# A change to a kernel

A Trainium2 kernel in raw Bass. Each change is traced through the code before it is run; then its result is given, and at the end why.

## The inputs

From the reference program:

~~~python
D_MODEL = 1024
BATCH = 1
SEQ = 256
DEPTH = 2
A_HEADS = 4
A_DK = 64
A_DV = 64
B_HEADS = 8
B_GROUPS = 2
B_HPG = B_HEADS // B_GROUPS
B_DH = 64
C_HEADS = 4
C_DH = 64
MIX_WIDTH = A_HEADS * A_DV + B_HEADS * B_DH + C_HEADS * C_DH
D_FF = 4 * D_MODEL
ROPE_THETA = 500000.0
ROT_DIM = B_DH // 4
EPS = 1e-6
NEG_BIG = -1e30
POS_BIG = 1e30
TINY = 1e-30
HGRN_CHUNK = 64
CMP_BLOCK = 32
CMP_STRIDE = 16
CMP_HIDDEN = 128
SEL_BLOCK = 64
SEL_TOPK = 16
WINDOW = 512
NSA_QBLOCK = 64
FOX_QBLOCK = 128
IN_SPLIT = (
    A_HEADS * A_DK, A_HEADS * A_DK, A_HEADS * A_DV, A_HEADS * A_DV,
    B_HEADS * B_DH,
    B_GROUPS * B_DH, B_GROUPS * B_DH,
    B_GROUPS * B_DH, B_GROUPS * B_DH,
    B_GROUPS * B_DH, B_GROUPS * B_DH,
    3 * B_HEADS,
    C_HEADS * C_DH, C_HEADS * C_DH, C_HEADS * C_DH, C_HEADS,
)
IN_WIDTH = sum(IN_SPLIT)
CTX_LEN = 256
GRID_W = 64
HALF = 0.5
D_FF_2 = 2816
N_ADA = 9
CONV_CH = 384
CONV_K = 31
N_HEADS = 8
Q_LORA = 384
KV_LORA = 256
QK_NOPE = 64
def setup_inputs(seed=0):
    out = dict(first_inputs(seed))
    for name, value in second_inputs(seed + 1).items():
        if name != "x":
            out[name + "_2"] = value
    return out
def setup_inputs(seed=0):
    import zlib
    import numpy as np
    out = dict(_drawn_inputs(seed))
    spreads = {}
    factors = {'norm1_g': 2.701,
     'hgrn_lb_logits': 4.128,
     'hgrn_onorm_g': 7.458,
     'nsa_qn_g': 8.0,
     'nsa_kn_g': 8.0,
     'nsa_cmp_pos': 8.0,
     'fox_qn_g': 8.0,
     'fox_kn_g': 8.0,
     'fox_fb': 54.104,
     'ctx_2': 8.0,
     'c_ctx_2': 3.484,
     'b_ada_2': 5.036,
     'g_ffn1_2': 8.0,
     'g_mix_2': 8.0,
     'b_dw_2': 63.257,
     'ln_g_conv_2': 64.0,
     'ln_b_conv_2': 64.0,
     'b_pw_conv_2': 50.68,
     'g_qnorm_2': 8.0,
     'w_uq_2': 4.855,
     'g_kvnorm_2': 8.0,
     'b_fourier_2': 57.067,
     'b_bgate_2': 41.358,
     'g_ffn2_2': 8.0,
     'g_final_2': 7.745}
    for name, (base, spread) in spreads.items():
        noise = np.random.default_rng([zlib.crc32(name.encode()), seed]).standard_normal(out[name].shape)
        drawn = base * np.exp(spread * noise) if base else spread * noise
        out[name] = jnp.asarray(drawn.astype(out[name].dtype))
    for name, factor in factors.items():
        out[name] = (out[name] * factor).astype(out[name].dtype)
    return out
~~~

## The kernel

This version passes the check below. Parts that the changes do not touch are left out, as marked.

~~~python
from contextlib import ExitStack
import itertools
import numpy as np
import concourse.bass as bass
from concourse import mybir
F32 = mybir.dt.float32
U32 = mybir.dt.uint32
F32R = mybir.dt.float32r
BF16 = mybir.dt.bfloat16
ALU = mybir.AluOpType
ACT = mybir.ActivationFunctionType
AX_X = mybir.AxisListType.X
P = 128
D = 1024
KT = D // P
T = 256
TT = T // P
DEPTH = 2
# ... lines 19 to 21 left out
DH = 64
# ... lines 23 to 25 left out
N_CMP = 15
# ... lines 27 to 29 left out
FF1 = 4 * D // P
FF2 = 22
# ... lines 32 to 37 left out
ROPE = 32
# ... lines 39 to 41 left out
COL_GROUP = 32
COL_GROUPS = 4
class Product:
    def __init__(self, chunk, group, n, tiles, split, split0, own, early, shift):
        self.early, self.shift = early, shift
        self.chunk, self.group, self.n, self.tiles, self.cpg = chunk, group, n, tiles, len(tiles)
        self.split, self.split0, self.own = split, split0, own
        self.both_early = (tiles[:2] == (8, 8) and split == (0, 1)) or (tiles == (8,) and split == (0,) and n > 10)
class Segment:
    def __init__(self, pattern, chunk, times, at):
        self.pattern, self.chunk, self.times, self.at = pattern, chunk, times, at
class Group:
    def __init__(self, m, at, i, per):
        self.m, self.at, self.i, self.per = m, at, i, per
# ... lines 56 to 59 left out
SLOTS = 4
SLOT_TILES = 8
# ... lines 62 to 73 left out
ADA_FROM = [0] + list(itertools.accumulate(ADA_QUADS))
# ... lines 75 to 78 left out
ALL_ROWS = 72 * DEPTH
ROWS_AT, ROW_STAGES = {}, (("ffn1", 0, FF2), ("ffn1_out", 0, KT), ("mrg_conv", 0, KT), ("mrg_four", 0, KT),
                           ("ffn2", 0, FF2), ("ffn2_out", 0, KT), ("ffn1", 1, FF2),
                           ("ffn1_out", 1, KT))
for name, l, n in ROW_STAGES:
    ROWS_AT[name, l] = sum(ADA_CHUNKS) + sum(x[2] for x in ROW_STAGES[:len(ROWS_AT)])
# ... lines 85 to 90 stand in the diff
def stream_plan():
    plan, chunk, group, split0 = {}, 0, 0, 0
    order = []
    for l in range(DEPTH):
        order += [("in_t", l, 18, (8,), (0,)), ("in_a", l, 7, (8, 8), ()), ("cmp", l, 1, (8,), ()),
                  ("ada", l, ADA_CHUNKS[l], (8,), ()), ("wo", l, 8, (8,), (0,)),
                  ("up", l, FF1, (8,), (0,)), ("down", l, 8, (8,) * 4, (0, 1, 2, 3))]
    for l in range(DEPTH):
        rows = (8,) if l == 0 else ()
        order += [("ffn1", l, FF2, (8, 8, 8), (0, 1)), ("ffn1_out", l, 8, (8, 8, 6, 8), (0, 1, 2)),
                  ("conv_in", l, CT, (8, 8), (0, 1)), ("lat_in", l, 10, (8,), (0,)),
                  ("uq", l, Q_TILES, (3,), ()), ("uk", l, QH // 2, (2,), ()), ("uv", l, 1, (8,), ()),
                  ("mrg_conv", l, 8, (8, 3) + rows, (0,)), ("mrg_four", l, 8, (8, 4) + rows, (0,)),
                  ("mrg_mla", l, 8, (8, 4), (0,)),
                  ("mix_out", l, 8, (8,), (0,)), ("ffn2", l, FF2, (8, 8) + rows, (0, 1)),
                  ("ffn2_out", l, 8, (8, 8, 6) + rows, (0, 1, 2))]
    for name, l, n, tiles, split in order:
        own = {"in_a": 1, "ffn1": 2, "ffn1_out": 3, "ffn2": 2, "ffn2_out": 3, "mrg_conv": 2,
               "mrg_four": 2}.get(name, len(tiles))
        early, shift = AHEAD.get((name, l), AHEAD.get(name, (1, 0)))
        plan[name, l] = Product(chunk, group, n, tiles, split, split0, own, early, shift)
        chunk += n * len(tiles)
# ... lines 113 to 119 left out
def segments():
    out, seen, pos = [], {}, 0
    for lin in PLAN.values():
        pattern = lin.tiles if len(set(lin.tiles)) > 1 else lin.tiles[:1]
        times = lin.n * lin.cpg // len(pattern)
# ... lines 125 to 140 left out
    at, out = 0, {}
# ... lines 142 to 223 left out
        for name, (at, n) in at_of.items():
# ... lines 225 to 229 left out
def pack_params(a):
    rows = {}
# ... lines 232 to 258 left out
        for name, (at, n) in at_of.items():
# ... lines 260 to 263 left out
def tiles(w):
# ... lines 265 to 273 left out
def pack_stream(a):
# ... lines 275 to 298 left out
    rows = np.concatenate([a["w_ada_2"][l].T.reshape(72, P, 8, P) for l in range(DEPTH)], 0)
# ... lines 300 to 356 left out
class Semaphores:
    def __init__(self, sem):
# ... lines 359 to 452 left out
        self.w_hi = sem("w_hi")
        self.w_lo = sem("w_lo")
        self.norm_value = sem("norm_value")
        self.norm_hi = sem("norm_hi")
        self.hid_lo = sem("hid_lo")
        self.split_normed = sem("split_normed")
        self.consts1 = sem("consts1")
        self.mix_hi = sem("mix_hi")
        self.mix_lo = sem("mix_lo")
        self.mrg_lo = sem("mrg_lo")
        self.branch_w = sem("branch_w")
        self.source_hi = sem("source_hi")
# ... lines 465 to 470 stand in the diff
        def sb(name, shape, dt=F32):
            at = free[0]
            free[0] += -(-4 * int(np.prod(shape[1:])) // 32) * 32
            assert free[0] <= nc.sbuf_usable_end, name
            return nc.alloc_sbuf_tensor_at(name, shape, dt, offset=at)
        def sem(name):
            return stack.enter_context(nc.semaphore(name))
        ring_at = free[0]
        ring = [sb(f"ring{n}", [P, SLOT_TILES * P]) for n in range(SLOTS)]
        w_lo = [nc.alloc_sbuf_tensor_at(f"w_lo{n}", [P, SLOT_TILES * P], F32R, offset=ring_at + 4 * SLOT_TILES * P * n)
                for n in range(SLOTS)]
        w_hi = sb("w_hi", [P, SLOTS, SLOT_TILES * P], F32R)
# ... lines 483 to 493 stand in the diff
        hid_lo_b = nc.alloc_sbuf_tensor_at("hid_lo_b", [P, 2, 2 * T], F32R, offset=work_at + 4 * 2048)
        mrg_hi = nc.alloc_sbuf_tensor_at("mrg_hi", [P, KT, 2 * T], F32R, offset=hid_at + 4 * 10 * 2 * T)
        mrg_lo = nc.alloc_sbuf_tensor_at("mrg_lo", [P, KT, 2 * T], F32R, offset=work_at + 4 * 4096)
        means_r = nc.alloc_sbuf_tensor_at("means_r", [P, 2, 2 * T], F32R, offset=work_at + 4 * 3072)
        con0 = sb("con0", [P, CONST_SETS[0][1]])
        con12 = sb("con12", [P, max(CONST_SETS[1][1], CONST_SETS[2][1] + 2 * D)])
        crow = con12[:, CONST_SETS[2][1]:CONST_SETS[2][1] + 2 * D]
        par0 = sb("par0", [P, PARAM_SETS[0][1]])
        par12 = sb("par12", [P, max(PARAM_SETS[1][1], PARAM_SETS[2][1])])
        mods = sb("mods", [P, DEPTH, 2 * 72])
        conds = sb("conds", [P, D])
        small = sb("small", [P, 405])
        sb("masks", [P, P])
        masks_at = free[0] - 4 * P
        mask_parts = nc.alloc_sbuf_tensor_at("mask_parts", [P, 2, P], BF16, offset=masks_at)
        ident_b, causal_b = mask_parts[:, 0, :], mask_parts[:, 1, :]
        sq = work[:, 4096:8192].rearrange("p (m t) -> p m t", t=2 * T)
        bank = [stack.enter_context(nc.psum_tensor(f"bank{b}", [P, 512], F32)) for b in range(8)]
# ... lines 512 to 525 left out
        limit = sum(x.n * x.cpg for x in PLAN.values()) if 2 in blocks else PLAN["ffn1", 0].chunk
# ... lines 527 to 548 left out
        (sm_b, pr_b, pt_b, rstd, lnb, fa_b, _, vtok_b, sg, kc, sga, mix_b, ada_row) = carve(
# ... lines 550 to 572 left out
        tmp2 = sm_b.rearrange("p (u t) -> p u t", u=2)
        tmp3 = pr_b.rearrange("p (u t) -> p u t", u=2)
# ... lines 575 to 591 left out
        used = [sem(f"used{s}") for s in range(SLOTS)]
        drained = [sem(f"drained{p}") for p in range(2)]
        s = Semaphores(sem)
        def turns(eng, lin, tail=0):
# ... lines 596 to 623 left out
        def slot_of(lin, g, c):
            return (lin.chunk + g.at * lin.cpg + c) % SLOTS
        def turn_of(lin, g, c):
            return (lin.chunk + g.at * lin.cpg + c) // SLOTS + g.i * (g.per * lin.cpg // SLOTS)
        def wait_weights(pe, lin, g, c):
            pe.wait_ge(landed[slot_of(lin, g, c)], (turn_of(lin, g, c) + 1) * 16)
        def split_number(lin, g, j):
            return lin.split0 + g.at * len(lin.split) + j + g.i * (g.per * len(lin.split))
        def split_high(act, lin, g, j):
# ... lines 633 to 635 left out
            slot = slot_of(lin, at, c)
            wait_weights(act, lin, at, c)
            w = lin.tiles[c] * P
            act.activation(w_hi[:, slot, 0:w], ring[slot][:, 0:w], ACT.Copy).then_inc(s.w_hi, 1)
        def wait_last(eng, lin):
            chunk = lin.chunk + (lin.n - 1) * lin.cpg + lin.own - 1
            eng.wait_ge(used[chunk % SLOTS], chunk // SLOTS + 1)
        def second_of(lin):
            if len(lin.split) > 1:
                return Group(0, 0, 0, period(lin.cpg)), lin.split[1]
            return Group(1, 1, 0, period(lin.cpg)), lin.split[0]
        def early_splits(split, eng, lin):
            for j in range(1, lin.early):
                split(eng, lin, Group(0, 0, 0, period(lin.cpg)), j)
        def split_low(eng, lin, g, j):
# ... lines 651 to 653 left out
            slot = slot_of(lin, at, c)
            number = split_number(lin, g, j)
            eng.wait_ge(s.w_hi, number + 1)
            w = lin.tiles[c] * P
            eng.tensor_tensor(w_lo[slot][:, 0:w], ring[slot][:, 0:w], w_hi[:, slot, 0:w].bitcast(F32),
                              ALU.subtract).then_inc(s.w_lo, 1)
        def first_split(split, eng, lin):
            split(eng, lin, Group(0, 0, 0, period(lin.cpg)), 0)
        def splits_ahead(split, eng, lin, g, following=None):
            for j in range(1, len(lin.split) + 1):
                split_ahead(split, eng, lin, g, j, following)
        def split_ahead(split, eng, lin, g, j, following=None):
# ... lines 666 to 674 left out
            elif following is not None and (at == 0 or at == 1 and not following.both_early and following.shift):
                split(eng, following, Group(0, 0, 0, period(following.cpg)), at)
        def wait_split(pe, lin, g, c):
            pe.wait_ge(s.w_lo, split_number(lin, g, lin.split.index(c)) + 1)
        def split_product(pe, lin, g, c, dst, wait_part, x_hi, x_lo, start=True, stop=True, order=None, by_row=False):
            wait_split(pe, lin, g, c)
            slot = slot_of(lin, g, c)
            order = order or range(lin.tiles[c])
            def low_pass(k):
                if g.at == 0:
                    wait_part(0, k)
                pe.matmul(dst, w_lo[slot][:, k * P:(k + 1) * P], x_hi(k), start=(start and k == order[0]), stop=False)
            def high_passes(k):
                high = w_hi[:, slot, k * P:(k + 1) * P]
                pe.matmul(dst, high, x_hi(k), start=False, stop=False)
                if g.at == 0:
                    wait_part(1, k)
                return pe.matmul(dst, high, x_lo(k), start=False, stop=(stop and k == order[-1]))
            if by_row and g.at == 0:
                for k in order:
                    low_pass(k)
                    mm = high_passes(k)
            else:
                for k in order:
                    low_pass(k)
# ... lines 700 to 705 stand in the diff
            return lambda k: hn_lo[:, k, 0:w]
        def parity(lin, g):
            return (lin.group + g.at) % 2
        def wait_banks(pe, lin, g):
            before = (lin.group + g.at) // 2 + g.i * (g.per // 2)
            if not (isinstance(before, int) and before == 0):
                pe.wait_ge(drained[parity(lin, g)], before)
        def wait_products(eng, lin, g):
            c = lin.own - 1
            eng.wait_ge(used[slot_of(lin, g, c)], turn_of(lin, g, c) + 1)
        def wait_drained(eng, lin, m):
            n = lin.group + m
            eng.wait_ge(drained[n % 2], n // 2 + 1)
# ... lines 719 to 745 left out
        def ada_pe(pe, l, t):
            for m in ada_started(l, t):
                h = [m < 4 * n for n in ADA_FROM[1:]].index(True)
                q, c = m // 4 - ADA_FROM[h], m % 4
                slot, turn = ada_chunk(m)
# ... lines 751 to 754 left out
                pe.wait_ge(landed[slot], (turn + 1) * 16)
                if m == 0:
                    pe.wait_ge(s.csilu, 1)
                for i in range(2):
                    k = 2 * c + i
                    rows = slice(k % COL_GROUPS * COL_GROUP, (k % COL_GROUPS + 1) * COL_GROUP)
# ... lines 761 to 763 left out
                mm.then_inc(used[slot], 1)
        def ada_act(act, l, t):
            for h in ada_done(l, t - 1):
                slot, turn = ada_chunk(4 * ADA_FROM[h + 1] - 1)
                act.wait_ge(used[slot], turn + 1)
# ... lines 769 to 771 left out
        def ada_dve(dve, l, t):
            for h in ada_done(l, t - 3):
                dve.wait_ge(s.ada_t, h + 1)
                quads, n = slice(ADA_FROM[h], ADA_FROM[h + 1]), 2 * ADA_QUADS[h]
                to = flat_mods.rearrange("p (q j c) -> p j q c", j=4, c=2)[:, :, quads, :]
# ... lines 777 to 782 left out
        def row_dot(dve, lin, g, c, to):
            slot = slot_of(lin, g, c)
# ... lines 785 to 788 left out
            dve.scalar_tensor_tensor(out=ring[slot][:, :], in0=ring[slot][:, :], scalar=1.0, in1=crow[:, D:2 * D],
                                     op0=ALU.mult, op1=ALU.mult, accum_out=to[:, 1:2]).then_inc(used[slot], 1)
# ... lines 791 to 797 left out
        def row_bias(dve, first, last):
            dve.drain()
            to = flat_mods[:, 2 * first:2 * last].rearrange("p (m c) -> p m c", c=2)
# ... lines 801 to 821 left out
        def norm_act(act, n, lin=None, before=None):
# ... lines 823 to 829 left out
            for c in range(w // T):
# ... lines 831 to 834 left out
                act.activation(rstd[:, t], lnb[:, t], ACT.Exp, scale=-0.5).then_inc(s.rstd, 1)
            if n < 2 * DEPTH:
                for k in range(KT):
                    act.wait_ge(s.norm_value, values_before(n) + k + 1)
                    act.activation(hn_hi[:, k, 0:w], sq[:, k, 0:w], ACT.Copy).then_inc(s.norm_hi, 1)
            elif is_split(n):
                l, which = divmod(n - 2 * DEPTH, 3)
                for k in range(KT):
# ... lines 843 to 847 left out
                    last.then_inc(s.norm_hi, 1)
# ... lines 849 to 866 left out
        def norm_low(dve, n, k):
            w = norm_width(n)
            dve.wait_ge(s.norm_hi, KT * n + k + 1)
# ... lines 870 to 875 left out
            last.then_inc(s.split_normed, 1)
# ... lines 877 to 904 left out
        def unit_scores(pe, x):
# ... lines 906 to 908 left out
            if x.kind == "cmp":
                for h in range(QH):
                    rows = slice(h % 2 * DH, h % 2 * DH + DH)
# ... lines 912 to 915 left out
            for hh in range(2):
                rows = slice(hh * DH, hh * DH + DH)
# ... lines 918 to 1083 left out
        def hg_pe(pe, l, k):
            for n in ([0] if k == SLOT_DIAG else []) + hg_step_at(k, 2):
# ... lines 1086 to 1093 left out
                for kt in range(2):
                    for tt in range(1 if far else TT):
                        for hh in range(2):
                            rows = slice(hh * DH, hh * DH + DH)
# ... lines 1098 to 1104 left out
        def hg_out_pe(pe, l):
            pe.wait_ge(s.hg_sc, (l + 1) * HG_STEPS)
            for kt in range(2):
                for hh in range(2):
                    rows, c0 = slice(hh * DH, hh * DH + DH), 128 + (2 * kt + hh) * DH
# ... lines 1110 to 1144 left out
        def hg_grow_dve(dve, l, n):
            dve.drain()
            if n == FAR:
# ... lines 1148 to 1155 left out
                dve.tensor_tensor(e[:, :, 0, :], e[:, :, 0, :], end(1), ALU.add).then_inc(s.hg_g, 1)
# ... lines 1157 to 1230 left out
        MIX_PARTS = (slice(0, 2), slice(2, 6), slice(6, 8))
        def mix_part(k):
            return 1 if k < 2 else 2 if k < 6 else 3
        def mix_high(act, l, part):
            rows = MIX_PARTS[part]
            act.activation(hn_hi[:, rows, 0:T], mixt[:, rows, :], ACT.Copy).then_inc(s.mix_hi, 1)
        def mix_low(dve, l, part):
            rows = MIX_PARTS[part]
            dve.wait_ge(s.mix_hi, 3 * l + part + 1)
            dve.tensor_tensor(hn_lo[:, rows, 0:T], mixt[:, rows, :], hn_hi[:, rows, 0:T].bitcast(F32),
                              ALU.subtract).then_inc(s.mix_lo, 1)
        def input_product(pe, lin, g, c, dst, norm, w):
            def wait_part(part, k):
                if c == 0:
                    pe.wait_ge((s.norm_hi, s.split_normed)[part], KT * norm + k + 1)
            split_product(pe, lin, g, c, dst, wait_part, normed_hi(w), normed_lo(w))
        def first_pair(pe, lin, n, w):
            at = [(Group(0, 0, 0, period(lin.cpg)), 0), second_of(lin)]
# ... lines 1249 to 1255 left out
            slot = [slot_of(lin, *at[c]) for c in range(2)]
            for c in range(2):
                pe.wait_ge(s.w_lo, lin.split0 + c + 1)
            for k in range(KT):
                pe.wait_ge(s.norm_hi, KT * n + k + 1)
                for c in range(2):
                    pe.matmul(dst[c], w_lo[slot[c]][:, k * P:(k + 1) * P], hn_hi[:, k, 0:w],
                              start=(k == 0), stop=False)
                    pe.matmul(dst[c], w_hi[:, slot[c], k * P:(k + 1) * P], hn_hi[:, k, 0:w], start=False, stop=False)
            for c in range(2):
                for k in range(KT):
                    if c == 0:
                        pe.wait_ge(s.split_normed, KT * n + k + 1)
                    mm = pe.matmul(dst[c], w_hi[:, slot[c], k * P:(k + 1) * P], hn_lo[:, k, 0:w],
                                   start=False, stop=(k == KT - 1))
                mm.then_inc(used[slot[c]], 1)
# ... lines 1272 to 1280 left out
        def hid_low(row):
            return hid_lo_a[:, row, :] if row < FF2 - 2 else hid_lo_b[:, row - FF2 + 2, :]
        def hidden_product(pe, lin, g, before, w):
            for c in range(lin.own):
                row = 8 * c
                split_product(pe, lin, g, c, bank[2 * parity(lin, g)][:, 0:w],
                              lambda part, k: pe.wait_ge(s.hid_lo, before + row + k + 1),
                              lambda k: hid_hi[:, row + k, 0:w], lambda k: hid_low(row + k)[:, 0:w],
                              start=(c == 0), stop=(c == lin.own - 1))
        def up_pe(pe, l):
# ... lines 1291 to 1299 stand in the diff
            which, part = divmod(m, 4)
            slot = slot_of(lin, g, c)
            if part == 0:
                pe.wait_ge(s.blocks, 2 * l + which + 1)
                if l:
                    pe.wait_ge(s.ada_out, 2 * l)
            wait_weights(pe, lin, g, c)
            for i in range(8):
                rows = slice(i % COL_GROUPS * COL_GROUP, (i % COL_GROUPS + 1) * COL_GROUP)
                mm = pe.matmul(bank[1 + 2 * which][rows, 0:P], bc_wide[:, which, 8 * part + i, :],
                               ring[slot][:, i * P:(i + 1) * P],
                               start=(part == 0 and i < COL_GROUPS), stop=(part == 3 and i >= COL_GROUPS))
            mm.then_inc(used[slot], 1)
# ... lines 1313 to 1316 left out
        def block1_pe(pe, l):
# ... lines 1318 to 1320 left out
            for m in range(lin.n):
                g = Group(m, m, 0, period(1))
                wait_banks(pe, lin, g)
                split_product(pe, lin, g, 0, bank[2 * parity(lin, g)][:, 0:T],
                              lambda part, k: pe.wait_ge((s.norm_hi, s.split_normed)[part], KT * 2 * l + k + 1),
                              normed_hi(T), normed_lo(T), by_row=True)
# ... lines 1327 to 1332 left out
            for m in range(lin.n):
# ... lines 1334 to 1338 left out
                for tt in range(TT):
                    q = slice(tt * P, (tt + 1) * P)
                    for k in range(KT):
                        mm = pe.matmul(bank[2 * parity(lin, g)][:, q], sq[:, k, q],
                                       ring[slot_of(lin, g, 0)][:, k * P:(k + 1) * P],
                                       start=(k == 0), stop=(k == KT - 1))
                mm.then_inc(used[slot_of(lin, g, 0)], 1)
# ... lines 1346 to 1394 left out
            for m in range(lin.n):
                g = Group(m, m, 0, period(1))
                wait_banks(pe, lin, g)
                split_product(pe, lin, g, 0, bank[2 * parity(lin, g)][:, 0:T],
                              lambda part, k: pe.wait_ge((s.mix_hi, s.mix_lo)[part], 3 * l + mix_part(k)),
                              normed_hi(T), normed_lo(T))
            up_pe(pe, l)
            lin = PLAN["down", l]
# ... lines 1403 to 1412 stand in the diff
            act.activation(cmp_row[:, which, :], bank[1 + 2 * which][:, 0:P], ACT.Copy).then_inc(s.cmp_row, 1)
        def row_gain(n, m):
            return param(f"norm{n % 2 + 1}@{n // 2}")[:, m:m + 1]
        def row_columns(n):
            return slice(n % 2 * T, (n % 2 + 1) * T)
        def row_high(act, n, m):
            act.activation(hn_hi[:, m, row_columns(n)], res[:, m, 0:T], ACT.Identity,
                           scale=row_gain(n, m)).then_inc(s.norm_hi, 1)
        def row_square(act, l, m):
            if m >= 2:
                act.wait_ge(s.squares, squares_before(2 * l + 1) + m - 1)
            act.activation(tmp3[:, m % 2, T:2 * T], res[:, m, 0:T], ACT.Square).then_inc(s.row_sq, 1)
# ... lines 1425 to 1431 left out
        def row_low(dve, n, m):
            dve.wait_ge(s.norm_hi, KT * n + m + 1)
            dve.scalar_tensor_tensor(out=hn_lo[:, m, row_columns(n)], in0=res[:, m, 0:T], scalar=row_gain(n, m),
                                     in1=hn_hi[:, m, row_columns(n)].bitcast(F32), op0=ALU.mult,
                                     op1=ALU.subtract).then_inc(s.split_normed, 1)
        def row_sum(dve, l, m):
            dve.wait_ge(s.row_sq, KT * l + m + 1)
            dve.tensor_tensor(sumsq[:, 0:T], sumsq[:, 0:T], tmp3[:, m % 2, T:2 * T], ALU.add).then_inc(s.squares, 1)
        def out_dve(dve, l):
# ... lines 1441 to 1444 left out
            for m in range(lin.n):
# ... lines 1446 to 1451 left out
                dve.tensor_tensor(res[:, m, 0:T], bank[2 * parity(lin, g)][:, 0:T], res[:, m, 0:T],
                                  ALU.add).then_inc(drained[parity(lin, g)], 1)
# ... lines 1454 to 1458 left out
        def late_act(act, l):
            act.wait_ge(s.mean_sq, streams_before(2 * l + 1) + 1)
            act.activation(lnb[:, 0:T], mean_bank(0), ACT.Ln, bias=eps_col)
            act.drain()
            act.activation(lnb[:, T:2 * T], lnb[:, 0:T], ACT.Exp, scale=-1.0).then_inc(s.rstd, 1)
        def input_rstd(act, l):
            act.wait_ge(s.mean_sq, streams_before(2 * l) + 1)
            act.activation(lnb[:, 0:T], mean_bank(0), ACT.Ln, bias=eps_col)
            act.drain()
            act.activation(rstd[:, 0:T], lnb[:, 0:T], ACT.Exp, scale=-0.5).then_inc(s.rstd, 1)
        def block1_act(act, l):
# ... lines 1470 to 1491 left out
            act.activation(sq_b, proj_b[:, 4 * T:14 * T], ACT.Square).then_inc(s.hn_sq, 1)
            wait_all_drained(act, lin)
            lin = PLAN["in_a", l]
            for m in range(lin.n):
                g = Group(m, m, 0, period(2))
                wait_products(act, lin, g)
                act.activation(vtok[:, :, m * P:(m + 1) * P],
                               bank[2 * parity(lin, g)][:, 0:T].rearrange("p (t c) -> p t c", t=TT),
                               ACT.Copy).then_inc(drained[parity(lin, g)], 1)
# ... lines 1501 to 1523 left out
            act.activation(ee, bank[6][:, :], ACT.Square).then_inc(s.hg_osq, 1)
# ... lines 1525 to 1534 left out
            act.activation(krot, bank[4][:, 0:2 * N_CMP], ACT.Square).then_inc(s.kc_sq, 1)
# ... lines 1536 to 1556 left out
                act.dma_start(res[:, :, T:2 * T], ctx_cm).then_inc(s.ctx_in, 16)
            if l == DEPTH - 1 and 2 in blocks:
                act.wait_ge(s.split_normed, KT * 2 * DEPTH)
                act.dma_start(con12[:, 0:CONST_SETS[2][1]], consts[2]).then_inc(s.consts2, 16)
                act.dma_start(par12[:, 0:PARAM_SETS[2][1]], params[2]).then_inc(s.consts2, 16)
                act.dma_start(crow, params[3]).then_inc(s.crow_in, 16)
# ... lines 1563 to 1575 stand in the diff
                        late_act(act, l)
            lin = PLAN["down", l]
            if l < DEPTH - 1:
                following = after_down(l)
                for m in range(lin.n):
                    splits_ahead(split_high, act, lin, Group(m, m, 0, period(lin.cpg)), following)
# ... lines 1582 to 1596 left out
        def input_scaled(dve, l, m):
# ... lines 1598 to 1602 left out
            dve.tensor_tensor(proj[:, m, :], bank[2 * parity(lin, g)][:, 0:T], rstd[:, 0:T],
                              ALU.mult).then_inc(drained[parity(lin, g)], 1)
        def square(dve, k, c0, c1):
            dve.tensor_tensor(pr_b[:, c0:c1], res[:, k, c0:c1], res[:, k, c0:c1], ALU.mult)
            dve.drain()
            return dve.tensor_tensor(sumsq[:, c0:c1], sumsq[:, c0:c1], pr_b[:, c0:c1], ALU.add)
# ... lines 1609 to 1613 left out
        def down_to_residual(dve, l, context=False):
# ... lines 1615 to 1617 left out
            dve.drain()
            dve.wait_ge(s.rstd, streams_before(2 * l + 1) + 1)
            for m in range(lin.n):
                g = Group(m, m, 0, period(lin.cpg))
                q = parity(lin, g)
                split_following(dve, lin, g, following)
# ... lines 1624 to 1631 stand in the diff
                if context and not is_last(g):
                    square(dve, g.m, T, 2 * T)
                dve.drain()
                if is_last(g):
                    for c in range(2 if context else 1):
                        square_last(dve, c)
# ... lines 1638 to 1648 left out
        def bounds_dve(dve):
# ... lines 1650 to 1655 left out
            dve.tensor_tensor(lb_u[:, 0:2], lb[:, 0:2], lb[:, 2:4], ALU.add)
# ... lines 1657 to 1663 left out
            dve.tensor_tensor(lb_t[:, 2:4], lb[:, 0:2], lb[:, 2:4], ALU.add)
# ... lines 1665 to 1667 left out
            dve.tensor_scalar(lb_u[:, 0:4], lb_t[:, 0:4], -1.0, 1.0, ALU.mult, ALU.add)
            dve.drain()
        def key_rotation_dve(dve, l, g, straight, turned):
# ... lines 1671 to 1677 left out
            dve.tensor_tensor(kd[:, g, :, :], kd[:, g, :, :], tmp, ALU.add).then_inc(s.rope, 1)
            dve.drain()
        def block1_dve(dve, l):
# ... lines 1681 to 1726 left out
            for u in range(2):
# ... lines 1728 to 1731 left out
                dve.tensor_tensor(qr[:, 2 * u:2 * u + 2, :], qr[:, 2 * u:2 * u + 2, :], tmp,
                                  ALU.add).then_inc(s.rope, 1)
# ... lines 1734 to 1757 left out
            dve.tensor_tensor(kcb, kcb, krot, ALU.add).then_inc(s.kc_done, 1)
            mix_low(dve, l, 0)
            attention_dve(dve, l, units_block1(l))
            first_split(split_low, dve, PLAN["wo", l])
            mix_low(dve, l, 1)
            mix_low(dve, l, 2)
# ... lines 1764 to 1776 stand in the diff
            if last:
                dve.wait_ge(s.ctx_in, 16)
                if 2 in blocks:
                    dve.wait_ge(s.consts2, 32)
                    dve.drain()
# ... lines 1782 to 1785 left out
        def block1_pool(pool, l):
# ... lines 1787 to 1795 left out
            for w in range(2):
                wait_drained(pool, PLAN["in_t", l], 14 + w)
                for g in range(2):
                    rows = slice(g * DH, g * DH + DH)
                    for h in range(2):
                        src = proj[rows, 14 + w, 16 * h:16 * h + 16 * N_CMP].rearrange("p (n l) -> p l n", l=16)
                        add = pos[rows, w, 16 * h:16 * h + 16].unsqueeze(2).broadcast_to([DH, 16, N_CMP])
                        last = pool.tensor_tensor(bc[rows, w, 16 * h:16 * h + 16, g, :], src, add, ALU.add)
# ... lines 1804 to 1934 left out
        def gated_add(dve, l, lin, which, w, following, w_next):
# ... lines 1936 to 1939 left out
            for g in turns(dve, lin, tail=2):
# ... lines 1941 to 1945 left out
                if is_last(g):
                    for c in range(w // T):
# ... lines 1948 to 1951 left out
                        if c == w // T - 1:
                            last.then_inc(drained[parity(lin, g)], 1)
# ... lines 1954 to 1961 left out
                last.then_inc(drained[parity(lin, g)], 1)
# ... lines 1963 to 1988 left out
        def ffn_act(act, l, which):
# ... lines 1990 to 1995 left out
            for g, prev in turns_behind(act, lin):
                if g is not None:
                    split_ahead(split_high, act, lin, g, 1, out)
                if prev is not None:
                    q = parity(lin, prev)
                    act.wait_ge(used[slot_of(lin, prev, 0)], turn_of(lin, prev, 0) + 1)
# ... lines 2002 to 2014 left out
        def ffn_dve(dve, l, which):
# ... lines 2016 to 2020 left out
            for g, prev in turns_behind(dve, lin):
                if g is not None:
                    split_ahead(split_low, dve, lin, g, 1, out)
                if prev is not None:
                    wait_products(dve, lin, prev)
                    dve.wait_ge(s.silu, prev.m + (before + 1))
                    q = parity(lin, prev)
                    dve.tensor_tensor(tmp3[:, q, 0:w], bank[2 * q + 1][:, 0:w], tmp2[:, q, 0:w],
                                      ALU.mult).then_inc(drained[q], 1)
# ... lines 2030 to 2123 left out
        def branch_pe(pe, l, b, g):
# ... lines 2125 to 2129 left out
            slot, dst = slot_of(lin, g, 1), bank[2 * parity(lin, g)][:, 0:w]
# ... lines 2131 to 2141 left out
            mm.then_inc(used[slot], 1)
        def branch_weights(pool, l, b, m):
            lin = PLAN[BRANCHES[b][0], l]
            g, w = Group(m, m, 0, period(lin.cpg)), BRANCHES[b][1] * P
            slot = slot_of(lin, g, 1)
# ... lines 2147 to 2203 left out
        def branch_act(act, l, b, g):
# ... lines 2205 to 2209 left out
            act.wait_ge(used[slot_of(lin, g, 0)], turn_of(lin, g, 0) + 1)
# ... lines 2211 to 2215 left out
        def branch_dve(dve, l, b, g):
# ... lines 2217 to 2231 left out
            if b == 0:
                one.then_inc(drained[q], 1)
            else:
                dve.drain()
                dve.tensor_tensor(mrg[:, g.m, 0:w], mrg[:, g.m, 0:w], tmp4[q][:, 0:w],
                                  ALU.add).then_inc(drained[q], 1)
# ... lines 2238 to 2246 left out
        def key_pair(copy, eng, l, m, *how):
# ... lines 2248 to 2252 left out
            last.then_inc(drained[parity(lin, g)], 1)
        def block2_pe(pe, l):
# ... lines 2255 to 2270 left out
            for m in range(lin.n):
# ... lines 2272 to 2277 left out
                mm.then_inc(used[slot_of(lin, g, 0)], 1)
# ... lines 2279 to 2290 left out
            for m in range(lin.n):
# ... lines 2292 to 2297 left out
                mm.then_inc(used[slot_of(lin, g, 0)], 1)
# ... lines 2299 to 2306 left out
            for g in turns(pe, lin):
# ... lines 2308 to 2319 left out
                mm.then_inc(used[slot_of(lin, g, 0)], 1)
# ... lines 2321 to 2338 left out
            for g in turns(pe, lin):
                wait_banks(pe, lin, g)
                split_product(pe, lin, g, 0, bank[2 * parity(lin, g)][:, 0:w],
                              lambda part, k: pe.wait_ge(s.mrg_lo, KT * l + k + 1),
                              lambda k: mrg_hi[:, k, 0:w], lambda k: mrg_lo[:, k, 0:w], by_row=True)
            ffn_pe(pe, l, 2)
        def block2_act(act, l):
# ... lines 2346 to 2357 left out
            for g in range(lin.n):
# ... lines 2359 to 2362 left out
                act.activation(z[:, g.m, 0:wg], bank[2 * parity(lin, g)][:, 0:wg],
                               ACT.Copy).then_inc(drained[parity(lin, g)], 1)
                if g.m == 5:
                    act.drain()
                    act.activation(q2[:, 3:6, 0:w], z[:, 3:6, 0:w], ACT.Square)
                    act.activation(q2[:, 6:8, :], z[:, 0:2, :], ACT.Square).then_inc(s.c_sq, 1)
# ... lines 2369 to 2371 left out
            for m in range(lin.n):
# ... lines 2373 to 2385 left out
                last.then_inc(drained[parity(lin, g)], 1)
# ... lines 2387 to 2389 left out
            act.activation(cvq[:, :, 0:w], cvo[:, :, 0:w], ACT.Square).then_inc(s.ln_sq, 1)
# ... lines 2391 to 2438 left out
        def block2_dve(dve, l):
# ... lines 2440 to 2445 left out
            for g in turns(dve, lin, tail=2):
# ... lines 2447 to 2449 left out
                dve.tensor_tensor(cvp[:, g.m, 0:seqs(l), PAD:PAD + T], both(bank[2 * parity(lin, g)], w),
                                  both(tmp2[:, parity(lin, g), :], w), ALU.mult).then_inc(drained[parity(lin, g)], 1)
# ... lines 2452 to 2478 left out
            dve.tensor_tensor(z[:, 2, 0:T], z[:, 2, 0:T], tmp3[:, 0, 0:T], ALU.add).then_inc(s.kr_done, 1)
            dve.drain()
            for u in range(ROPE_TILES):
# ... lines 2482 to 2485 left out
                for j in range(ROPES):
                    rows = slice(ROPE * j, ROPE * (j + 1))
# ... lines 2488 to 2525 left out
        def _(sp):
            sp.dma_start(res[:, 0:KT // 2, 0:T], x_cm[:, 0:KT // 2, :]).then_inc(s.x_in, 16)
            for seg in SEGMENTS:
# ... lines 2529 to 2533 left out
                def load(k, at, i):
                    for c, w in enumerate(seg.pattern):
                        chunk = seg.chunk + at * n_pat + c
                        slot, turn = chunk % SLOTS, chunk // SLOTS + i * (per * n_pat // SLOTS)
                        if not (isinstance(turn, int) and turn == 0):
                            sp.wait_ge(used[slot], turn)
# ... lines 2540 to 2544 left out
                        sp.dma_start(ring[slot][:, 0:w * P], streams[w][number]).then_inc(landed[slot], 16)
# ... lines 2546 to 2617 left out
        def _(pool):
# ... lines 2619 to 2621 left out
            if 2 in blocks:
                for l in range(DEPTH):
                    pad_pool(pool, l)
                    if seqs(l) > 1:
                        pool.wait_ge(s.w_lo, PLAN["lat_in", l].split0)
# ... lines 2627 to 2649 left out
~~~

## The check

Each version is built for the chip and then run in the instruction-level simulator with its race detector on. The run must end, and the outputs must be finite and agree with the reference within bounds. A version can fail by a data race, a semaphore race, a deadlock, NaN or inf, wrong values, a read of memory that it has not written, or a refusal by the build. The simulator fills memory that was never written with NaN and refuses most reads of bytes that still belong to an earlier tile.

## Change 1, to the kernel above

~~~diff
--- before.py
+++ after.py
@@ -85,6 +85,7 @@
 assert ROWS_AT["ffn1_out", 1] + KT - 2 == ALL_ROWS
 FIRST_ROWS = 5
 VALUES_AT = 6
+UP_PITCH = FF2 * 2 + 4608 // T
 AHEAD = {"in_t": (3, 1), "up": (3, 1), "down": (2, 1), ("ffn1", 0): (2, 0), ("ffn2", 0): (2, 0), ("conv_in", 0): (2, 0),
          ("ffn1", 1): (2, 0), ("conv_in", 1): (2, 0), ("ffn2", 1): (3, 1),
          ("ffn2_out", 1): (2, 1)}
@@ -465,6 +466,7 @@
         self.source_lo = sem("source_lo")
         self.up_v = sem("up_v")
         self.up_lo = sem("up_lo")
+        self.up_sum = sem("up_sum")
 def kernel_program(nc, streams, consts, params, x_cm, ctx_cm, out_cm, blocks=(1, 2)):
     with ExitStack() as stack:
         free = [-(-nc.sbuf_base // 32) * 32]
@@ -483,11 +485,13 @@
         res = sb("res", [P, KT, 2 * T])
         hn_hi = sb("hn_hi", [P, KT, 2 * T], F32R)
         hn_lo = sb("hn_lo", [P, KT, 2 * T], F32R)
+        hn_both = nc.alloc_sbuf_tensor_at("hn_both", [P, 2, KT, 2 * T], F32R, offset=free[0] - 4 * 2 * KT * 2 * T)
         hid = sb("hid", [P, FF2 * 2 * T])
         hid_at = free[0] - 4 * FF2 * 2 * T
         work_at = free[0]
         work = sb("work", [P, 14336])
         up_hi = nc.alloc_sbuf_tensor_at("up_hi", [P, FF1, T], F32R, offset=hid_at)
+        up_both = nc.alloc_sbuf_tensor_at("up_both", [P, 2, UP_PITCH, T], F32R, offset=hid_at)
         up_lo = nc.alloc_sbuf_tensor_at("up_lo", [P, FF1, T], F32R, offset=work_at + 4 * 4608)
         hid_hi = nc.alloc_sbuf_tensor_at("hid_hi", [P, FF2, 2 * T], F32R, offset=hid_at)
         hid_lo_a = nc.alloc_sbuf_tensor_at("hid_lo_a", [P, FF2 - 2, 2 * T], F32R, offset=work_at + 4 * 4096)
@@ -700,6 +704,30 @@
                 for k in order:
                     mm = high_passes(k)
             mm.then_inc(used[slot_of(lin, g, c)], 1)
+        def joined_product(pe, lin, g, c, wait_part, x_hi, x_both, start=True, stop=True, half=0):
+            wait_split(pe, lin, g, c)
+            slot, to = slot_of(lin, g, c), bank[2 * parity(lin, g) + half]
+            rows = lin.tiles[c]
+            def low_pass(k):
+                if g.at == 0:
+                    wait_part(0, k)
+                return pe.matmul(to[:, 0:T], w_lo[slot][:, k * P:(k + 1) * P], x_hi(k), start=False,
+                                 stop=(stop and k == rows - 1))
+            def high_pass(k):
+                if g.at == 0:
+                    wait_part(1, k)
+                pe.matmul(to.rearrange("p (u t) -> p u t", u=2), w_hi[:, slot, k * P:(k + 1) * P], x_both(k),
+                          start=(start and k == 0), stop=(stop and k == rows - 1))
+            if g.at == 0:
+                for k in range(rows):
+                    high_pass(k)
+                    mm = low_pass(k)
+            else:
+                for k in range(rows):
+                    high_pass(k)
+                for k in range(rows):
+                    mm = low_pass(k)
+            mm.then_inc(used[slot], 1)
         def normed_hi(w):
             return lambda k: hn_hi[:, k, 0:w]
         def normed_lo(w):
@@ -1291,9 +1319,9 @@
             lin, n = PLAN["up", l], 2 * l + 1
             for g in turns(pe, lin):
                 wait_banks(pe, lin, g)
-                split_product(pe, lin, g, 0, bank[2 * parity(lin, g)][:, 0:T],
-                              lambda part, k: pe.wait_ge((s.norm_hi, s.split_normed)[part], KT * n + k + 1),
-                              lambda k: hn_hi[:, k, T:2 * T], lambda k: hn_lo[:, k, T:2 * T], by_row=True)
+                joined_product(pe, lin, g, 0,
+                               lambda part, k: pe.wait_ge((s.norm_hi, s.split_normed)[part], KT * n + k + 1),
+                               lambda k: hn_hi[:, k, T:2 * T], lambda k: hn_both[:, :, k, T:2 * T])
                 if isinstance(g.m, int) and g.m == 1:
                     norm_pe(pe, n)
         def compress_pe(pe, l, m, lin, g, c):
@@ -1403,10 +1431,10 @@
             for g in turns(pe, lin):
                 wait_banks(pe, lin, g)
                 for c in range(lin.cpg):
-                    split_product(pe, lin, g, c, bank[2 * parity(lin, g)][:, 0:T],
-                                  lambda part, k: pe.wait_ge(s.up_lo, FF1 * l + 8 * c + k + 1),
-                                  lambda k: up_hi[:, 8 * c + k, :], lambda k: up_lo[:, 8 * c + k, :],
-                                  start=(c == 0), stop=(c == lin.cpg - 1))
+                    joined_product(pe, lin, g, c,
+                                   lambda part, k: pe.wait_ge(s.up_lo, FF1 * l + 8 * c + k + 1),
+                                   lambda k: up_hi[:, 8 * c + k, :], lambda k: up_both[:, :, 8 * c + k, :],
+                                   start=(c == 0), stop=(c == lin.cpg - 1))
         def compress_row(act, l, which, lin, g, c):
             slot = slot_of(lin, g, c)
             act.wait_ge(used[slot], turn_of(lin, g, c) + 1)
@@ -1563,13 +1591,14 @@
             lin = PLAN["up", l]
             for g, prev in turns_behind(act, lin):
                 if prev is not None:
-                    wait_products(act, lin, prev)
+                    act.wait_ge(s.up_sum, prev.m + (FF1 * l + 1))
                     q = parity(lin, prev)
-                    act.activation(tmp2[:, q, 0:T], bank[2 * q][:, 0:T], ACT.Relu).then_inc(drained[q], 1)
+                    act.activation(tmp2[:, q, T:2 * T], tmp2[:, q, 0:T], ACT.Relu).then_inc(drained[q], 1)
                     act.drain()
                     if not (isinstance(prev.m, int) and prev.m < 2):
                         act.wait_ge(s.up_lo, prev.m + (FF1 * l - 1))
-                    act.activation(tmp3[:, q, 0:T], tmp2[:, q, 0:T], ACT.Square).then_inc(s.up_v, 1)
+                    act.activation(tmp3[:, q, 0:T], tmp2[:, q, T:2 * T], ACT.Square)
+                    act.activation(up_hi[:, prev.m, :], tmp2[:, q, T:2 * T], ACT.Square).then_inc(s.up_v, 1)
                 if g is not None:
                     splits_ahead(split_high, act, lin, g, PLAN["down", l])
                     if isinstance(g.m, int) and g.m == 3:
@@ -1624,8 +1653,10 @@
                 if l < DEPTH - 1 and g.m:
                     row_low(dve, 2 * l + 2, g.m - 1)
                 wait_products(dve, lin, g)
-                dve.tensor_tensor(tmp2[:, q, 0:T], bank[2 * q][:, 0:T], lnb[:, T:2 * T],
-                                  ALU.mult).then_inc(drained[q], 1)
+                dve.tensor_reduce(tmp2[:, q, 0:T], bank[2 * q].rearrange("p (u t) -> p t u", u=2), AX_X,
+                                  ALU.add).then_inc(drained[q], 1)
+                dve.drain()
+                dve.tensor_tensor(tmp2[:, q, 0:T], tmp2[:, q, 0:T], lnb[:, T:2 * T], ALU.mult)
                 dve.drain()
                 dve.tensor_tensor(res[:, g.m, 0:T], tmp2[:, q, 0:T], res[:, g.m, 0:T],
                                   ALU.add).then_inc(s.res_row, 1)
@@ -1764,13 +1795,16 @@
             out_dve(dve, l)
             lin = PLAN["up", l]
             for g, prev in turns_behind(dve, lin):
+                if prev is not None:
+                    q = parity(lin, prev)
+                    wait_products(dve, lin, prev)
+                    dve.tensor_reduce(tmp2[:, q, 0:T], bank[2 * q].rearrange("p (u t) -> p t u", u=2), AX_X,
+                                      ALU.add).then_inc(s.up_sum, 1)
                 if g is not None:
                     splits_ahead(split_low, dve, lin, g, PLAN["down", l])
                 if prev is not None:
                     q = parity(lin, prev)
                     dve.wait_ge(s.up_v, prev.m + (FF1 * l + 1))
-                    dve.tensor_copy(up_hi[:, prev.m, :], tmp3[:, q, 0:T])
-                    dve.drain()
                     dve.tensor_tensor(up_lo[:, prev.m, :], tmp3[:, q, 0:T], up_hi[:, prev.m, :].bitcast(F32),
                                       ALU.subtract).then_inc(s.up_lo, 1)
             last = l == DEPTH - 1
~~~

### Trace

1. The hunks in order.
- `UP_PITCH = FF2 * 2 + 4608 // T` = 44 + 18 = 62.
- New semaphore `up_sum`.
- New F32R names: `hn_both` [P, 2, 8, 512] and `up_both` [P, 2, 62, 256].
- `joined_product`: a 512-column `high_pass` into the whole bank and a 256-column `low_pass` into columns 0:T.
- `up_pe` and the "down" product call it.
- ScalarE "up" loop: waits on `up_sum`, Relu goes from `tmp2[:, q, 0:T]` to `tmp2[:, q, T:2T]`, and a second Square writes `up_hi`.
- `down_to_residual`: reduce of the two bank halves, drain, multiply.
- VectorE "up" loop: reduce into `tmp2[:, q, 0:T]` with `up_sum`; the `tensor_copy` to `up_hi` and its drain go.

2. Do the aliases cover the right bytes? `hn_hi` and `hn_lo` are 8·512·4 = 16384 B each, and `hn_both` starts at `free[0] - 32768`. So index 0 is `hn_hi` and index 1 is `hn_lo`. `hid` is 22·512 = 11264 words, so `up_lo` starts 11264 + 4608 = 15872 words past `hid_at`, and 62·256 = 15872. `up_both[:, 1, r]` is therefore `up_lo[:, r]`. The alias ends at word 31744, while `hid` plus `work` end at 25600; the rest overlaps the tensors allocated next (`con0`, `con12`, and on). Reads reach row 31 only, ending at word 15872 + 8192 = 24064, inside `work`. No new space is taken from `free`.

3. Are the new operands legal? The moving operand `up_both[:, :, r, :]` has a step of 15872 elements and `hn_both` one of 4096. Both are below 32768, the step that the Trainium skill, "SBUF — State Buffer", says fails code generation. The alias row is 31744 elements, so the step stays inside the row. The output is 2·256 = 512 fp32, one bank. The reduce reads PSUM as its single tensor input and writes SBUF, which VectorE may do. ScalarE writes F32R `up_hi`, as `split_high` does with `act.activation(w_hi[...], ..., ACT.Copy)`. Writers under the names `hn_hi`, `hn_lo`, `up_hi`, `up_lo` fill the bytes that the aliases read; nothing writes under `hn_both` or `up_both`, and the addresses agree by step 2.

4. Accumulation flags. For "up", m = 0: `high_pass(0)` has `start=True`, clears the bank's bits and writes all 512 columns. `low_pass(0)` adds on 0:256. Later passes add. For "down", only c = 0, k = 0 starts. Columns 0:256 hold w_hi·x_hi + w_lo·x_hi and columns 256:512 hold w_hi·x_lo, so the reduce gives the former three-term sum. At k = 7, `high_pass` carries `stop=True` and `low_pass(7)` follows with `start=False`. The Trainium skill, "PSUM — Partial Sum Buffer", states that the last flag leaves the bits set, so the hardware adds.

5. PE input waits. At `g.at == 0`, `high_pass(k)` waits `split_normed >= KT*n + k + 1`. `row_low` increments it only after `dve.wait_ge(s.norm_hi, KT * n + m + 1)`, so both halves of `hn_both` are written. For "down", `up_lo >= 32l + 8c + k + 1` follows `up_v`, which now rides on the Square that writes `up_hi`. `used[slot]` rides on the last `low_pass`, and matmuls complete in program order. Columns T:2T of banks 0 and 2 are new to these products. `norm_pe` and `mean_bank` are left out, so their bank is not judged.

6. Semaphore counts, l = 0. VectorE increments `up_sum` once for each prev.m = 0..31. ScalarE waits 1, 2, ..., 32, and 33..64 for l = 1. There is one producer in a fixed order. `drained[q]` still gets one increment a group from Relu, which now follows the reduce that reads the bank, so the bank is free when the PE's `wait_banks` passes.

7. Can the loop close a cycle? On VectorE trip (g = m+1, prev = m) the reduce needs only PE group m, whose split was issued on an earlier trip. ScalarE then runs Relu, the Squares and `split_high`; VectorE's `split_low` waits `w_hi` after its reduce, then waits `up_v`, already given. PE group m+2 needs `drained` from Relu m. No wait points forward, so no deadlock appears in the printed lines.

8. Reuse of `tmp2[:, q, 0:T]` in "up". Reduce m+2 overwrites what Relu m read. The chain is Relu m → `drained[q]` → `wait_banks` for group m+2 → `used` → `wait_products`, which orders them. For m = 0 and 1, the earlier users of `sm_b` are attention steps that precede "wo" through `mix_hi` and `mix_lo`.

9. Reuse of `tmp2[:, q, T:2T]`. Relu m+2 overwrites what both Squares of m read. Between them stands the `act.drain()` after Relu m+1, which waits for the Squares of m. For the last trips, m = 30 and 31, VectorE in "down" touches only columns 0:T.

10. The read in the subtraction. `dve.tensor_tensor(up_lo..., tmp3[:, q, 0:T], up_hi...)` waits `up_v >= m + 32l + 1`. `up_hi` is written by the instruction that carries the increment. `tmp3` is written by the Square before it, which carries none. Is that write ordered? The PSUM page states that the ScalarE queue is strict FIFO, and the increment fires at completion of the later instruction on that queue. `block2_act` prints the same shape with two Squares and one `c_sq` increment, and the FIFO statement is what closes the question. The overwrite of `tmp3[:, q]` at m+2 is held by `act.wait_ge(s.up_lo, prev.m + (FF1 * l - 1))`: for m = 2 it waits 1, the subtraction of m = 0.

11. The removed copy and drain. The drain ordered the copy before the subtraction, and both go together. The `up_hi` write moves to ScalarE; it follows `up_sum`, hence all "wo" and attention work over `hid`, and the "down" reads of layer l−1 ended before `drained` and `res_row` of that layer. Did the drain also separate other VectorE work? The reduce, `split_low` and the subtraction touch `tmp2`, the ring and `up_lo`, all disjoint. `tmp3[:, q, T:2T]` of `row_square` is a different column range.

12. `down_to_residual`. Reduce, drain, multiply in place, drain, add to `res`, and a `dve.drain()` follows. `drained[q]` sits on the reduce, the only bank reader. The first reduce into `tmp2[:, q, 0:T]` follows Relu 30 and 31 through `up_v`, which VectorE waited on. `lnb[:, T:2T]` is covered by the `rstd` wait ahead of the loop.

13. Values. `up_hi` is the rounded Square and `tmp3` the fp32 Square of the same input, so `up_lo` is their difference as before. Relu sees the full sum.

14. Weighing. No printed line shows a certain fault. The riskiest new access is the subtraction's read of `tmp3[:, q, 0:T]`, closed by `.then_inc(s.up_v, 1)` on the next ScalarE instruction. Next come the alias reads, closed by `UP_PITCH` = 62, and the `low_pass` after a `stop=True` pass, which a check could refuse. The version is expected to pass.

Verdict before the run: it passes the check (chance of passing: 77 in 100).

### Result

The version read memory that it had not written, or went out of bounds.

~~~text
RuntimeError: Attempt to read data for sbuf tensor hn_both_61 (id: 18) accessed memory that's potentially conflicting with
  - hn_hi_59 (line 477, 
~~~

## Why change 1 failed

Another version passed the same check. Against the failing version (the hunks that bear on the fault; one other is left out):

~~~diff
--- before.py
+++ after.py
@@ -483,16 +483,14 @@
                 for n in range(SLOTS)]
         w_hi = sb("w_hi", [P, SLOTS, SLOT_TILES * P], F32R)
         res = sb("res", [P, KT, 2 * T])
-        hn_hi = sb("hn_hi", [P, KT, 2 * T], F32R)
-        hn_lo = sb("hn_lo", [P, KT, 2 * T], F32R)
-        hn_both = nc.alloc_sbuf_tensor_at("hn_both", [P, 2, KT, 2 * T], F32R, offset=free[0] - 4 * 2 * KT * 2 * T)
+        hn_both = sb("hn_both", [P, 2, KT, 2 * T], F32R)
+        hn_hi, hn_lo = hn_both[:, 0, :, :], hn_both[:, 1, :, :]
         hid = sb("hid", [P, FF2 * 2 * T])
         hid_at = free[0] - 4 * FF2 * 2 * T
         work_at = free[0]
         work = sb("work", [P, 14336])
-        up_hi = nc.alloc_sbuf_tensor_at("up_hi", [P, FF1, T], F32R, offset=hid_at)
         up_both = nc.alloc_sbuf_tensor_at("up_both", [P, 2, UP_PITCH, T], F32R, offset=hid_at)
-        up_lo = nc.alloc_sbuf_tensor_at("up_lo", [P, FF1, T], F32R, offset=work_at + 4 * 4608)
+        up_hi, up_lo = up_both[:, 0, 0:FF1, :], up_both[:, 1, 0:FF1, :]
         hid_hi = nc.alloc_sbuf_tensor_at("hid_hi", [P, FF2, 2 * T], F32R, offset=hid_at)
         hid_lo_a = nc.alloc_sbuf_tensor_at("hid_lo_a", [P, FF2 - 2, 2 * T], F32R, offset=work_at + 4 * 4096)
         hid_lo_b = nc.alloc_sbuf_tensor_at("hid_lo_b", [P, 2, 2 * T], F32R, offset=work_at + 4 * 2048)
~~~

The message refuses a read of `hn_both_61` because the bytes belong to `hn_hi_59`. The change allocates `hn_both` as a separate tensor at `free[0] - 4 * 2 * KT * 2 * T`, 32768 B back, over `hn_hi` and `hn_lo`. For odd n, `row_high` writes columns T:2T as `hn_hi`, `row_low` as `hn_lo`, and nothing writes as `hn_both`. The only printed reader is `high_pass` in `up_pe`, through `hn_both[:, :, k, T:2 * T]`, likely first at l = 0, k = 0.

The deciding rule is the simulator's, shown by the message: most reads under one tensor of bytes last written under another are refused. The older aliases escape it where printed: `split_low` reads as `ring[slot]` what the DMA wrote as `ring[slot]`, and writes as `w_lo[slot]` what the PE reads as `w_lo[slot]`.

The repair allocates `hn_both = sb(...)` and takes `hn_hi, hn_lo` as its slices, so writer and reader share one tensor. It does the same for `up_hi, up_lo` in `up_both`, whose reads in "down" would likely be refused as well (not run). No address moves, so the lines mend the refused read without altering data. By the code only the checker objects: the addresses coincide, and `split_normed`, which follows `norm_hi`, orders both writes before the read.

The trace in hindsight. Step 3 held the deciding fact and dismissed it: "nothing writes under `hn_both` or `up_both`, and the addresses agree by step 2". It assumed that equal addresses suffice, although the check refuses most reads of bytes that still belong to an earlier tile. The printed `row_high` and `row_low` write as `hn_hi` and `hn_lo`, while `up_pe` reads as `hn_both`; that mismatch forecast the refusal. Step 14 repeated the error with "the alias reads, closed by `UP_PITCH` = 62", which settles position only, and its "No printed line shows a certain fault" was false.

The numbers of step 2 recount correctly: 16384, 15872, 24064, 31744. The last suspicion of step 14, a `low_pass` after `stop=True`, is not what the message reports; one hunk of the passing version is left out, so the printed lines do not show whether that version keeps it.

To carry over. When a change adds a separately allocated tensor over existing SBUF tensors so that one operand spans them, list the writers under the new tensor before its first read. If all writers use the old tensors, the simulator refuses most such reads even when addresses and waits are right.
